# A change to a kernel

A Trainium2 kernel in Tile. Each change is traced through the code before it is run; then its result is given, and at the end why.

## The inputs

From the reference program:

~~~python
D_MODEL = 2048
BATCH = 1
SEQ = 256
DEPTH = 1
DEC_BATCH = 8
DEC_SEQ = 8
PAST_LEN = 2048
PAGE_SIZE = 128
D_A = D_MODEL
D_B = D_MODEL
CONV_A_WIDTH = 3
CONV_B_WIDTH = 31
D_FF = ((8 * D_MODEL // 3 + 255) // 256) * 256
RMS_EPS = 1e-6
LN_EPS = 1e-5
IN_SPLITS = [D_A, 2 * D_A, 3 * D_A, 3 * D_A + D_B, 3 * D_A + 2 * D_B, 3 * D_A + 2 * D_B + D_MODEL]
N_IN = 3 * D_A + 2 * D_B + 2 * D_MODEL
kernel_name = "hybrid_shortconv_conformerconv_decode_step"
_drawn_inputs = setup_inputs
def setup_inputs(seed: int = 0) -> dict:
    key = jax.random.key(seed)
    ks = jax.random.split(key, 20)
    f32 = jnp.float32
    nrm = lambda k, shape, scale: jax.random.normal(k, shape, f32) * scale
    return {
        "x_prompt": nrm(ks[0], (BATCH, SEQ, D_MODEL), 1.0),
        "x_sample": nrm(ks[1], (DEC_BATCH, DEC_SEQ, D_MODEL), 1.0),
        "state_conv_a": nrm(ks[2], (DEPTH, DEC_BATCH, CONV_A_WIDTH - 1, D_A), 0.5),
        "state_conv_b": nrm(ks[3], (DEPTH, DEC_BATCH, CONV_B_WIDTH - 1, D_B), 0.5),
        "norm_mix_g": 1.0 + nrm(ks[4], (DEPTH, D_MODEL), 0.02),
        "w_in": nrm(ks[5], (DEPTH, D_MODEL, N_IN), D_MODEL ** -0.5),
        "conv_a_w": nrm(ks[6], (DEPTH, CONV_A_WIDTH, D_A), CONV_A_WIDTH ** -0.5),
        "w_out_a": nrm(ks[7], (DEPTH, D_A, D_MODEL), D_A ** -0.5),
        "conv_b_w": nrm(ks[8], (DEPTH, CONV_B_WIDTH, D_B), CONV_B_WIDTH ** -0.5),
        "conv_b_bias": nrm(ks[9], (DEPTH, D_B), 0.02),
        "ln_b_g": 1.0 + nrm(ks[10], (DEPTH, D_B), 0.02),
        "ln_b_b": nrm(ks[11], (DEPTH, D_B), 0.02),
        "w_out_b": nrm(ks[12], (DEPTH, D_B, D_MODEL), D_B ** -0.5),
        "w_o": nrm(ks[13], (DEPTH, D_MODEL, D_MODEL), D_MODEL ** -0.5),
        "norm_ffn_g": 1.0 + nrm(ks[14], (DEPTH, D_MODEL), 0.02),
        "w_gate": nrm(ks[15], (DEPTH, D_MODEL, D_FF), D_MODEL ** -0.5),
        "w_up": nrm(ks[16], (DEPTH, D_MODEL, D_FF), D_MODEL ** -0.5),
        "w_down": nrm(ks[17], (DEPTH, D_FF, D_MODEL), D_FF ** -0.5),
        "final_norm_g": 1.0 + nrm(ks[18], (D_MODEL,), 0.02),
    }
def setup_inputs(seed=0):
    import zlib
    import numpy as np
    out = dict(_drawn_inputs(seed))
    spreads = {}
    factors = {'conv_b_bias': 4.284,
     'ln_b_g': 7.909,
     'ln_b_b': 8.0,
     'norm_ffn_g': 4.273,
     'final_norm_g': 2.845}
    for name, (base, spread) in spreads.items():
        noise = np.random.default_rng([zlib.crc32(name.encode()), seed]).standard_normal(out[name].shape)
        drawn = base * np.exp(spread * noise) if base else spread * noise
        out[name] = __import__('jax').numpy.asarray(drawn.astype(out[name].dtype))
    for name, factor in factors.items():
        out[name] = (out[name] * factor).astype(out[name].dtype)
    return out
~~~

## The kernel

This version passes the check below.

~~~python
from contextlib import ExitStack
import concourse.bass as bass
import concourse.tile as tile
from concourse import mybir
from concourse.masks import make_identity
from concourse._compat import with_exitstack
F32 = mybir.dt.float32
F32R = mybir.dt.float32r
I32 = mybir.dt.int32
AF = mybir.ActivationFunctionType
ALU = mybir.AluOpType
PSUM = bass.MemoryType.PSUM
P = 128
D = 2048
NC = D // P
T = 320
TP = 256
SB, SS = 8, 8
TS = SB * SS
WA, WB = 3, 31
DFF = 5632
NF = DFF // P
RMS_EPS = 1e-6
LN_EPS = 1e-5
KP = 4
NB = 256
RAW_BUFS = 5
SPL_BUFS = 3
SLOTS = 100
DMA_AHEAD = 4
SPL_AHEAD = 2
@with_exitstack
def trunk_kernel(ctx: ExitStack, tc: tile.TileContext, a):
    nc = tc.nc
    ve, ac, te = nc.vector, nc.scalar, nc.tensor
    const = ctx.enter_context(tc.tile_pool(name="const", bufs=1))
    io = ctx.enter_context(tc.tile_pool(name="io", bufs=3))
    wp = ctx.enter_context(tc.tile_pool(name="wp", bufs=SPL_BUFS))
    cp = ctx.enter_context(tc.tile_pool(name="cp", bufs=SLOTS))
    sm = ctx.enter_context(tc.tile_pool(name="sm", bufs=1))
    ps_acc = ctx.enter_context(tc.tile_pool(name="ps_acc", bufs=6, space=PSUM))
    ps_t = ctx.enter_context(tc.tile_pool(name="ps_t", bufs=2, space=PSUM))
    uid = [0]
    def nm(s):
        uid[0] += 1
        return f"{s}_{uid[0]}"
    def slot(s, dt=F32, shape=(P, T)):
        return cp.tile(list(shape), dt, tag="c", name=nm(s))
    def iot(s, rows=P):
        return io.tile([rows, D], F32, tag="io", name=nm(s))
    def pst(s, shape=(P, 512)):
        return ps_t.tile(list(shape), F32, tag="t", name=nm(s))
    xv = [a["x_prompt"][0, 0:P], a["x_prompt"][0, P:TP], a["x_sample"].rearrange("b t d -> (b t) d")]
    blk = [(0, P), (P, P), (2 * P, TS)]
    HD = D // 2
    xt = [iot("xt") for _ in range(3)]
    def load_x(half):
        hs = slice(half * HD, (half + 1) * HD)
        for i in range(3):
            nc.sync.dma_start(out=xt[i][: blk[i][1], hs], in_=xv[i][:, hs])
    grow = const.tile([NC, P], F32, name="grow")
    nc.scalar.dma_start(out=grow, in_=a["norm_mix_g"].rearrange("o (c p) -> (o c) p", p=P))
    load_x(0)
    ident = const.tile([P, P], F32, name="ident")
    make_identity(nc, ident)
    ones = const.tile([P, P], F32, name="ones")
    nc.gpsimd.memset(ones, 1.0)
    warm = const.tile([P, 1], F32, name="warm")
    ac.activation(out=warm, in_=ones[:, 0:1], func=AF.Sigmoid)
    gmix = const.tile([P, NC], F32, name="gmix")
    pp = pst("pp")
    te.transpose(out=pp[:, 0:NC], in_=grow, identity=ident[:NC, :NC])
    ve.tensor_copy(out=gmix, in_=pp[:, 0:NC])
    prow = const.tile([P, 5, P], F32, name="prow")
    prm = const.tile([P, 5 * P], F32, name="prm")
    def load_params():
        r0 = 16
        for n, rows in (("norm_ffn_g", 16), ("conv_b_bias", 16), ("ln_b_g", 16), ("ln_b_b", 16)):
            nc.sync.dma_start(out=prow[r0 : r0 + rows, 0, :], in_=a[n].rearrange("o (c p) -> (o c) p", p=P))
            r0 += rows
        nc.sync.dma_start(out=prow[0:16, 0, :], in_=a["final_norm_g"].rearrange("(c p) -> c p", p=P))
        nc.sync.dma_start(out=prow[80:128, 0, :], in_=a["conv_a_w"].rearrange("o j (c p) -> (o j c) p", p=P))
        cbv = a["conv_b_w"].rearrange("o j (c p) -> (o j c) p", p=P)
        nc.sync.dma_start(out=prow[:, 1:4, :], in_=cbv[0:384].rearrange("(t q) p -> q t p", q=P))
        nc.sync.dma_start(out=prow[0:112, 4, :], in_=cbv[384:496])
        pp = pst("pp")
        for t in range(4):
            te.transpose(out=pp[:, t * P : (t + 1) * P], in_=prow[:, t, :], identity=ident)
        ve.tensor_copy(out=prm[:, 0:512], in_=pp)
        pp = pst("pp")
        te.transpose(out=pp[:, 0:112], in_=prow[0:112, 4, :], identity=ident[:112, :112])
        ve.tensor_copy(out=prm[:, 512:624], in_=pp[:, 0:112])
    def col(i):
        return prm[:, i : i + 1]
    g_mix = lambda c: gmix[:, c : c + 1]
    g_fin = lambda c: col(c)
    g_ffn = lambda c: col(16 + c)
    b_cb = lambda c: col(32 + c)
    g_ln = lambda c: col(48 + c)
    b_ln = lambda c: col(64 + c)
    w_ca = lambda j, c: col(80 + j * 16 + c)
    w_cb = lambda j, c: col(128 + j * 16 + c)
    pieces = []
    units = []
    def unit(w, n0, k0, nk, acts, post):
        u = {"post": post, "acts": acts, "nk": nk, "pieces": []}
        for k in range(0, nk, KP):
            q = {"w": w, "n0": n0, "k0": k0 + k, "ka": k, "n": min(KP, nk - k)}
            u["pieces"].append(len(pieces))
            pieces.append(q)
        units.append(u)
    nload = [0]
    nsplit = [0]
    def load_to(i):
        while nload[0] <= min(i, len(pieces) - 1):
            q = pieces[nload[0]]
            n = q["n"]
            r = wp.tile([P, KP, NB], F32, tag="raw", bufs=RAW_BUFS, name=nm("raw"))
            nc.sync.dma_start(
                out=r[:, :n, :],
                in_=q["w"][q["k0"] * P : (q["k0"] + n) * P, q["n0"] : q["n0"] + NB].rearrange("(k p) n -> p k n", p=P),
            )
            q["raw"] = r
            nload[0] += 1
    def split_to(i):
        while nsplit[0] <= min(i, len(pieces) - 1):
            q = pieces[nsplit[0]]
            load_to(nsplit[0])
            n = q["n"]
            h = wp.tile([P, KP, NB], F32R, tag="whi", name=nm("whi"))
            l = wp.tile([P, KP, NB], F32R, tag="wlo", name=nm("wlo"))
            ac.copy(out=h[:, :n, :], in_=q["raw"][:, :n, :])
            ve.tensor_tensor(out=l[:, :n, :], in0=q["raw"][:, :n, :], in1=h[:, :n, :].bitcast(F32), op=ALU.subtract)
            q["hi"], q["lo"] = h, l
            nsplit[0] += 1
    bg = []
    def pump(us):
        while bg and us > 0:
            c, f = bg.pop(0)
            f()
            us -= c
    def drain():
        pump(1e9)
    def run(u, budget, pre=None, ahead=SPL_AHEAD, outer=False):
        acc = [ps_acc.tile([P, 512], F32, tag="acc", name=nm("acc")) for _ in range(2)]
        hi, lo = u["acts"]()
        nk = u["nk"]
        def prod(q, k, j):
            kk = q["ka"] + k
            wh = q["hi"][:, k, j * P : (j + 1) * P]
            wl = q["lo"][:, k, j * P : (j + 1) * P]
            o = acc[j][:, :T]
            te.matmul(o, wh, hi[kk], start=(kk == 0), stop=False)
            te.matmul(o, wh, lo[kk], start=False, stop=False)
            te.matmul(o, wl, hi[kk], start=False, stop=(kk == nk - 1))
        for n, pi in enumerate(u["pieces"]):
            load_to(pi + DMA_AHEAD)
            if pre:
                pre(n)
            split_to(pi + ahead)
            q = pieces[pi]
            if not outer:
                for k in range(q["n"]):
                    for j in range(2):
                        prod(q, k, j)
            pump(budget)
        if outer:
            for j in range(2):
                for pi in u["pieces"]:
                    for k in range(pieces[pi]["n"]):
                        prod(pieces[pi], k, j)
                u["post"](acc, j)
        else:
            u["post"](acc)
    def hilo(val, s):
        h = slot(s + "h", F32R)
        l = slot(s + "l", F32R)
        ac.copy(out=h, in_=val)
        ve.tensor_tensor(out=l, in0=val, in1=h.bitcast(F32), op=ALU.subtract)
        return h, l
    def rsqrt(v, y, t, shape):
        s = tuple(slice(0, x) for x in shape)
        vv, yy, tt = v[s], y[s], t[s]
        ve.tensor_scalar(out=tt.bitcast(I32), in0=vv.bitcast(I32), scalar1=1, scalar2=None, op0=ALU.logical_shift_right)
        ve.tensor_scalar(
            out=yy.bitcast(I32), in0=tt.bitcast(I32), scalar1=-1.0, scalar2=float(0x5F3759DF), op0=ALU.mult, op1=ALU.add
        )
        for _ in range(3):
            ve.tensor_tensor(out=tt, in0=yy, in1=vv, op=ALU.mult)
            ve.scalar_tensor_tensor(out=tt, in0=tt, scalar=-0.5, in1=yy, op0=ALU.mult, op1=ALU.mult)
            ve.scalar_tensor_tensor(out=yy, in0=tt, scalar=1.5, in1=yy, op0=ALU.add, op1=ALU.mult)
    def csum(dst, src, c):
        if c == 0:
            ve.tensor_copy(out=dst, in_=src)
        else:
            ve.tensor_tensor(out=dst, in0=dst, in1=src, op=ALU.add)
    xs = tc.dram_tile([NC, P, T], F32, name="x_scratch")
    ss = sm.tile([P, 3], F32, name="ss")
    ss2 = sm.tile([P, 3], F32, name="ss2")
    rst = sm.tile([P, 3], F32, name="rst")
    rtmp = sm.tile([P, 3], F32, name="rtmp")
    rb = sm.tile([P, T], F32, name="rb")
    ve.memset(ss, 1.0)
    ve.memset(ss2, 1.0)
    xc = [None] * NC
    r_hi, r_lo = [None] * NC, [None] * NC
    h_hi, h_lo = [None] * NC, [None] * NC
    def x_chunk(c):
        px = ps_acc.tile([P, 512], F32, tag="acc", name=nm("px"))
        for i, (t0, n) in enumerate(blk):
            te.transpose(out=px[:, t0 : t0 + n], in_=xt[i][:n, c * P : (c + 1) * P], identity=ident[:n, :n])
        r_hi[c] = slot("rh", F32R)
        r_lo[c] = slot("rl", F32R)
        ac.activation(out=r_hi[c], in_=px[:, :T], func=AF.Copy, scale=g_mix(c))
        ve.scalar_tensor_tensor(
            out=r_lo[c], in0=px[:, :T], scalar=g_mix(c), in1=r_hi[c].bitcast(F32), op0=ALU.mult, op1=ALU.subtract
        )
        xc[c] = slot("xc")
        if c % 2:
            ve.tensor_copy(out=xc[c], in_=px[:, :T])
        else:
            ac.copy(out=xc[c], in_=px[:, :T])
    def x_stat():
        for i, (_, n) in enumerate(blk):
            j1 = wp.tile([P, HD], F32, tag="raw", bufs=RAW_BUFS, name=nm("junk"))
            j2 = wp.tile([P, HD], F32, tag="raw", bufs=RAW_BUFS, name=nm("junk"))
            ac.activation(out=j1[:n, :], in_=xt[i][:n, 0:HD], func=AF.Square, accum_out=ss[:n, i : i + 1])
            ve.scalar_tensor_tensor(
                out=j2[:n, :], in0=xt[i][:n, HD:D], scalar=1.0, in1=xt[i][:n, HD:D],
                op0=ALU.mult, op1=ALU.mult, accum_out=ss2[:n, i : i + 1],
            )
        ve.tensor_tensor(out=ss, in0=ss, in1=ss2, op=ALU.add)
        ve.tensor_scalar(out=ss, in0=ss, scalar1=1.0 / D, scalar2=RMS_EPS, op0=ALU.mult, op1=ALU.add)
        rsqrt(ss, rst, rtmp, (P, 3))
        rps = pst("rps")
        for i, (t0, n) in enumerate(blk):
            dg = slot("dg", shape=(P, P))
            ve.tensor_scalar(out=dg[:n, :n], in0=ident[:n, :n], scalar1=rst[:n, i : i + 1], scalar2=None, op0=ALU.mult)
            te.matmul(rps[:, t0 : t0 + n], ones[:n, :], dg[:n, :n], start=(i == 0), stop=(i == 2), skip_group_check=True)
        ve.tensor_copy(out=rb, in_=rps[:, :T])
    def x_norm(c):
        nc.sync.dma_start(out=xs[c], in_=xc[c])
        hr = slot("hr")
        ve.scalar_tensor_tensor(out=hr, in0=xc[c], scalar=g_mix(c), in1=rb, op0=ALU.mult, op1=ALU.mult)
        h_hi[c], h_lo[c] = hilo(hr, "h")
    acts_r = lambda: (r_hi, r_lo)
    acts_h = lambda: (h_hi, h_lo)
    lnacc = sm.tile([P, T], F32, name="lnacc")
    stb = []
    def load_states():
        sbv = a["state_conv_b"].rearrange("o b j d -> (o b j) d")
        for i in range(2):
            t = iot("stb", 120)
            nc.sync.dma_start(out=t, in_=sbv[i * 120 : (i + 1) * 120])
            stb.append(t)
    def states_through():
        nc.sync.dma_start(out=a["new_b_s"][0, :, 0 : WB - 1 - SS, :], in_=a["state_conv_b"][0, :, SS : WB - 1, :])
    w_in = a["w_in"][0]
    O_B, O_C, O_V, O_GA, O_GB, O_SA, O_SB = (i * D for i in range(7))
    cb = [None] * NC
    sg = {}
    ex = [None] * NC
    def conv_b_tasks(c, up, ext):
        tasks = []
        def first():
            cb[c] = slot("cb")
            ac.activation(out=cb[c], in_=up, func=AF.Identity, scale=w_cb(WB - 1, c), bias=b_cb(c))
        def tap(j):
            s = WB - 1 - j
            o = cb[c][:, s:TP]
            ve.scalar_tensor_tensor(out=o, in0=up[:, 0 : TP - s], scalar=w_cb(j, c), in1=o, op0=ALU.mult, op1=ALU.add)
            o = cb[c][:, TP:T].rearrange("p (b t) -> p b t", b=SB)
            ve.scalar_tensor_tensor(out=o, in0=ext[:, :, j : j + SS], scalar=w_cb(j, c), in1=o, op0=ALU.mult, op1=ALU.add)
        tasks.append((0.1, first))
        for j in range(WB - 2, -1, -1):
            tasks.append((0.45, lambda j=j: tap(j)))
        tasks.append((0.4, lambda: csum(lnacc, cb[c], c)))
        return tasks
    def post_gb(b, raw):
        def f(acc):
            if b == 0:
                x_stat()
                load_states()
                load_params()
            for j in range(2):
                s = slot("sg")
                if raw:
                    ve.tensor_tensor(out=s, in0=acc[j][:, :T], in1=rb, op=ALU.mult)
                    ac.activation(out=s, in_=s, func=AF.Sigmoid)
                else:
                    ac.activation(out=s, in_=acc[j][:, :T], func=AF.Sigmoid)
                sg[2 * b + j] = s
                c = 2 * b + j
                pt = pst("sT")
                for i in range(2):
                    te.transpose(out=pt[:, i * 120 : (i + 1) * 120], in_=stb[i][:, c * P : (c + 1) * P], identity=ident[:120, :120])
                ex[c] = slot("ext", shape=(P, SB, WB - 1 + SS))
                ac.copy(out=ex[c][:, :, 0 : WB - 1], in_=pt[:, 0:240].rearrange("p (b j) -> p b j", b=SB))
        return f
    def post_ga(b, raw):
        def f(acc):
            uo = slot("uo", shape=(WB - 1 + TS, NB))
            for j in range(2):
                c = 2 * b + j
                up = slot("up")
                ext = ex[c]
                ve.tensor_tensor(out=up, in0=acc[j][:, :T], in1=sg.pop(c), op=ALU.mult)
                if raw:
                    ve.tensor_tensor(out=up, in0=up, in1=rb, op=ALU.mult)
                ac.copy(out=ext[:, :, WB - 1 :], in_=up[:, TP:T].rearrange("p (b t) -> p b t", b=SB))
                pt = pst("uT")
                te.transpose(out=pt[: WB - 1 + TS, 0:P], in_=up[:, TP - (WB - 1) : T], identity=ident)
                ac.copy(out=uo[:, j * P : (j + 1) * P], in_=pt[: WB - 1 + TS, 0:P])
                bg.extend(conv_b_tasks(c, up, ext))
            cs = slice(b * NB, (b + 1) * NB)
            nc.sync.dma_start(out=a["new_b_p"][0, 0, :, cs], in_=uo[: WB - 1])
            nc.sync.dma_start(out=a["new_b_s"][0, :, WB - 1 - SS : WB - 1, cs], in_=uo[WB - 1 :])
        return f
    csb = {}
    cva = {}
    sta = []
    a_hi, a_lo = [None] * NC, [None] * NC
    def post_c(b):
        def f(acc):
            if not sta:
                t = iot("sta", 16)
                nc.scalar.dma_start(out=t, in_=a["state_conv_a"].rearrange("o b j d -> (o b j) d"))
                sta.append(t)
            for j in range(2):
                s = slot("cs")
                ac.copy(out=s, in_=acc[j][:, :T])
                csb[2 * b + j] = s
        return f
    def post_v(b):
        def f(acc):
            vo = slot("vo", shape=(18, NB))
            for j in range(2):
                c = 2 * b + j
                cvp = slot("cvp")
                cve = slot("cve", shape=(P, SB, WA - 1 + SS))
                pt = pst("aT")
                te.transpose(out=pt[:, 0:16], in_=sta[0][:16, c * P : (c + 1) * P], identity=ident[:16, :16])
                ac.copy(out=cve[:, :, 0 : WA - 1], in_=pt[:, 0:16].rearrange("p (b j) -> p b j", b=SB))
                ve.tensor_tensor(out=cvp, in0=acc[j][:, :T], in1=csb.pop(c), op=ALU.mult)
                ac.copy(out=cve[:, :, WA - 1 :], in_=cvp[:, TP:T].rearrange("p (b t) -> p b t", b=SB))
                cvl = slot("cvl", shape=(P, 18))
                ac.copy(
                    out=cvl.rearrange("p (i t) -> p i t", t=2),
                    in_=cvp[:, TP - SS : T].rearrange("p (i t) -> p i t", t=SS)[:, :, SS - 2 :],
                )
                pt = pst("vT")
                te.transpose(out=pt[:18, 0:P], in_=cvl, identity=ident)
                ac.copy(out=vo[:, j * P : (j + 1) * P], in_=pt[:18, 0:P])
                o = slot("ca")
                os_ = o[:, TP:T].rearrange("p (b t) -> p b t", b=SB)
                ac.activation(out=o, in_=cvp, func=AF.Copy, scale=w_ca(2, c))
                for t in (1, 0):
                    s_ = WA - 1 - t
                    oo = o[:, s_:TP]
                    ve.scalar_tensor_tensor(out=oo, in0=cvp[:, 0 : TP - s_], scalar=w_ca(t, c), in1=oo, op0=ALU.mult, op1=ALU.add)
                    ve.scalar_tensor_tensor(out=os_, in0=cve[:, :, t : t + SS], scalar=w_ca(t, c), in1=os_, op0=ALU.mult, op1=ALU.add)
                cva[c] = o
            cs = slice(b * NB, (b + 1) * NB)
            nc.sync.dma_start(out=a["new_a_p"][0, 0, :, cs], in_=vo[:2])
            nc.sync.dma_start(out=a["new_a_s"][0, :, :, cs], in_=vo[2:])
        return f
    def post_b(b):
        def f(acc):
            for j in range(2):
                c = 2 * b + j
                v = slot("av")
                ve.tensor_tensor(out=v, in0=acc[j][:, :T], in1=cva.pop(c), op=ALU.mult)
                a_hi[c], a_lo[c] = hilo(v, "a")
        return f
    mu = rb
    lnv = sm.tile([P, T], F32, name="lnv")
    lnr = sm.tile([P, T], F32, name="lnr")
    lnt = sm.tile([P, T], F32, name="lnt")
    z_hi, z_lo = [None] * NC, [None] * NC
    def ln_tasks():
        tasks = []
        def mean():
            p = pst("mu")
            te.matmul(p[:, :T], ones, lnacc, start=True, stop=True)
            ve.tensor_scalar(out=mu, in0=p[:, :T], scalar1=1.0 / D, scalar2=None, op0=ALU.mult)
        tasks.append((0.5, mean))
        def center(c):
            ve.tensor_tensor(out=cb[c], in0=cb[c], in1=mu, op=ALU.subtract)
            q = slot("sq")
            ac.activation(out=q, in_=cb[c], func=AF.Square)
            csum(lnacc, q, c)
        for c in range(NC):
            tasks.append((0.8, lambda c=c: center(c)))
        def var():
            p = pst("var")
            te.matmul(p[:, :T], ones, lnacc, start=True, stop=True)
            ve.tensor_scalar(out=lnv, in0=p[:, :T], scalar1=1.0 / D, scalar2=LN_EPS, op0=ALU.mult, op1=ALU.add)
            rsqrt(lnv, lnr, lnt, (P, T))
        tasks.append((5.0, var))
        def norm(c):
            z = cb[c]
            ve.tensor_tensor(out=z, in0=z, in1=lnr, op=ALU.mult)
            s = slot("sz")
            ac.activation(out=s, in_=z, func=AF.Sigmoid, scale=g_ln(c), bias=b_ln(c))
            ve.tensor_scalar(out=z, in0=z, scalar1=g_ln(c), scalar2=b_ln(c), op0=ALU.mult, op1=ALU.add)
            ve.tensor_tensor(out=z, in0=z, in1=s, op=ALU.mult)
        for c in range(NC):
            tasks.append((1.1, lambda c=c: norm(c)))
        return tasks
    def zsplit(c):
        z_hi[c], z_lo[c] = hilo(cb[c], "z")
    gts = {}
    m_a = [None] * NC
    m_hi, m_lo = [None] * NC, [None] * NC
    def post_gate(b):
        def f(acc):
            for j in range(2):
                s = slot("gt")
                ac.activation(out=s, in_=acc[j][:, :T], func=AF.Sigmoid)
                gts[2 * b + j] = s
        return f
    def post_ya(b):
        def f(acc):
            for j in range(2):
                c = 2 * b + j
                m_a[c] = slot("ma")
                ve.tensor_tensor(out=m_a[c], in0=acc[j][:, :T], in1=gts.pop(c), op=ALU.mult)
        return f
    def post_yb(b):
        def f(acc):
            for j in range(2):
                c = 2 * b + j
                t = slot("mt")
                ve.tensor_tensor(out=t, in0=acc[j][:, :T], in1=gts.pop(c), op=ALU.mult)
                ve.tensor_tensor(out=t, in0=t, in1=m_a[c], op=ALU.add)
                m_hi[c], m_lo[c] = hilo(t, "m")
        return f
    x2 = [None] * NC
    g_hi, g_lo = [None] * NC, [None] * NC
    facc, rf = lnacc, lnr
    def post_o(b):
        def f(acc):
            for j in range(2):
                c = 2 * b + j
                xr = slot("xr")
                nc.sync.dma_start(out=xr, in_=xs[c])
                x2[c] = slot("x2")
                ve.tensor_tensor(out=x2[c], in0=acc[j][:, :T], in1=xr, op=ALU.add)
                h = slot("gh", F32R)
                l = slot("gl", F32R)
                ac.activation(out=h, in_=x2[c], func=AF.Copy, scale=g_ffn(c))
                ve.scalar_tensor_tensor(out=l, in0=x2[c], scalar=g_ffn(c), in1=h.bitcast(F32), op0=ALU.mult, op1=ALU.subtract)
                g_hi[c], g_lo[c] = h, l
                q = slot("sq")
                ac.activation(out=q, in_=x2[c], func=AF.Square)
                csum(facc, q, c)
        return f
    def ffn_stat():
        p = pst("fv")
        te.matmul(p[:, :T], ones, facc, start=True, stop=True)
        ve.tensor_scalar(out=lnv, in0=p[:, :T], scalar1=1.0 / D, scalar2=RMS_EPS, op0=ALU.mult, op1=ALU.add)
        rsqrt(lnv, rf, lnt, (P, T))
    f_hi, f_lo = [None] * NF, [None] * NF
    fp = {}
    def post_g(f0):
        def f(acc):
            for j in range(2):
                t = slot("ft")
                s = slot("fs")
                ve.tensor_tensor(out=t, in0=acc[j][:, :T], in1=rf, op=ALU.mult)
                ac.activation(out=s, in_=t, func=AF.Sigmoid)
                ve.tensor_tensor(out=t, in0=t, in1=s, op=ALU.mult)
                ve.tensor_tensor(out=t, in0=t, in1=rf, op=ALU.mult)
                fp[f0 + j] = t
        return f
    def post_u(f0):
        def f(acc):
            for j in range(2):
                t = fp.pop(f0 + j)
                ve.tensor_tensor(out=t, in0=acc[j][:, :T], in1=t, op=ALU.mult)
                f_hi[f0 + j], f_lo[f0 + j] = hilo(t, "f")
        return f
    def post_d1(b):
        def f(acc):
            for j in range(2):
                c = 2 * b + j
                ve.tensor_tensor(out=x2[c], in0=acc[j][:, :T], in1=x2[c], op=ALU.add)
        return f
    yt = []
    pv = []
    outs = [a["y_prompt"][0, 0:P], a["y_prompt"][0, P:TP], a["y_sample"].rearrange("b t d -> (b t) d")]
    def tok_sum(src, first, last):
        for i, (t0, n) in enumerate(blk):
            te.matmul(pv[0][:n, i : i + 1], src[:, t0 : t0 + n], ones[:, 0:1], start=(first and i == 0), stop=last, skip_group_check=True)
    def last_chunk(acc, c):
        x3 = x2[c]
        ve.tensor_tensor(out=x3, in0=acc[:, :T], in1=x3, op=ALU.add)
        xg = slot("xg")
        q = slot("sq")
        ac.activation(out=q, in_=x3, func=AF.Square)
        ve.tensor_scalar(out=xg, in0=x3, scalar1=g_fin(c), scalar2=None, op0=ALU.mult)
        return xg, q
    def post_d2(b):
        def f(acc, only=None):
            if not yt:
                yt.extend(iot("yt") for _ in range(3))
            for j in range(2) if only is None else (only,):
                c = 2 * b + j
                xg, q = last_chunk(acc[j], c)
                fin = c == NC - 1
                if fin:
                    pv.append(pst("pv"))
                    tok_sum(facc, True, False)
                    tok_sum(q, False, True)
                else:
                    csum(facc, q, c)
                pa = ps_acc.tile([P, 512], F32, tag="acc", name=nm("ya"))
                for i, (t0, n) in enumerate(blk):
                    te.transpose(out=pa[:n, i * P : (i + 1) * P], in_=xg[:, t0 : t0 + n], identity=ident)
                if fin:
                    finish(pa)
                else:
                    cs = slice(c * P, (c + 1) * P)
                    ac.copy(out=yt[0][:, cs], in_=pa[:, 0:P])
                    ac.copy(out=yt[1][:, cs], in_=pa[:, P : 2 * P])
                    ac.copy(out=yt[2][:TS, cs], in_=pa[:TS, 2 * P : 3 * P])
        return f
    def finish(pa):
        p = pv[0]
        ve.tensor_scalar(out=ss[:, 0:2], in0=p[:, 0:2], scalar1=1.0 / D, scalar2=RMS_EPS, op0=ALU.mult, op1=ALU.add)
        ve.tensor_scalar(out=ss[:TS, 2:3], in0=p[:TS, 2:3], scalar1=1.0 / D, scalar2=RMS_EPS, op0=ALU.mult, op1=ALU.add)
        rsqrt(ss, rst, rtmp, (P, 3))
        for i, (_, n) in enumerate(blk):
            r = rst[:n, i : i + 1]
            for h in range(2):
                lo_, hi_ = h * HD, h * HD + HD - h * P
                md = lo_ + 640
                ve.tensor_scalar(out=yt[i][:n, lo_:md], in0=yt[i][:n, lo_:md], scalar1=r, scalar2=None, op0=ALU.mult)
                ac.activation(out=yt[i][:n, md:hi_], in_=yt[i][:n, md:hi_], func=AF.Copy, scale=r)
                if h:
                    ve.tensor_scalar(out=yt[i][:n, hi_:D], in0=pa[:n, i * P : (i + 1) * P], scalar1=r, scalar2=None, op0=ALU.mult)
                nc.sync.dma_start(out=outs[i][:, h * HD : (h + 1) * HD], in_=yt[i][:n, h * HD : (h + 1) * HD])
    wg, wu, wd = a["w_gate"][0], a["w_up"][0], a["w_down"][0]
    seq = []
    def add(w, n0, k0, nk, acts, post, budget, **kw):
        unit(w, n0, k0, nk, acts, post)
        seq.append((len(units) - 1, budget, kw))
    def mark(f):
        seq.append((f, 0, None))
    def pre_x(n):
        for c in range(4 * n, 4 * n + 4):
            x_chunk(c)
    def pre_h(base):
        def f(n):
            c = base + 2 * n
            if 0 <= c < NC:
                x_norm(c)
                x_norm(c + 1)
        return f
    BG1, BG2, BG3 = 1.15, 1.15, 1.5
    for b in range(NC // 2):
        raw = b < 2
        acts = acts_r if raw else acts_h
        kg = {"pre": pre_x, "ahead": 1} if b == 0 else {"pre": pre_h(8)} if b == 1 else {}
        ka = {"pre": pre_h(0)} if b == 0 else {}
        add(w_in, O_GB + b * NB, 0, NC, acts, post_gb(b, raw), BG1, **kg)
        add(w_in, O_GA + b * NB, 0, NC, acts, post_ga(b, raw), BG1, **ka)
    mark(states_through)
    for b in range(NC // 2):
        add(w_in, O_C + b * NB, 0, NC, acts_h, post_c(b), BG2)
        add(w_in, O_V + b * NB, 0, NC, acts_h, post_v(b), BG2)
        add(w_in, O_B + b * NB, 0, NC, acts_h, post_b(b), BG2)
    mark(lambda: bg.extend(ln_tasks()))
    for b in range(NC // 2):
        add(w_in, O_SA + b * NB, 0, NC, acts_h, post_gate(b), BG3)
        add(a["w_out_a"][0], b * NB, 0, NC, lambda: (a_hi, a_lo), post_ya(b), BG3)
    mark(drain)
    mark(lambda: bg.extend((0.4, lambda c=c: zsplit(c)) for c in range(NC)))
    for b in range(NC // 2):
        add(w_in, O_SB + b * NB, 0, NC, acts_h, post_gate(b), BG3)
    mark(drain)
    for b in range(NC // 2):
        add(a["w_out_b"][0], b * NB, 0, NC, lambda: (z_hi, z_lo), post_yb(b), 0)
    for b in range(NC // 2):
        add(a["w_o"][0], b * NB, 0, NC, lambda: (m_hi, m_lo), post_o(b), 0)
    mark(ffn_stat)
    HF = NF // 2
    for half in range(2):
        for b in range(HF // 2):
            f0 = half * HF + 2 * b
            add(wg, f0 * P, 0, NC, lambda: (g_hi, g_lo), post_g(f0), 0)
            add(wu, f0 * P, 0, NC, lambda: (g_hi, g_lo), post_u(f0), 0)
        acts = lambda half=half: (f_hi[half * HF : (half + 1) * HF], f_lo[half * HF : (half + 1) * HF])
        for b in range(NC // 2):
            add(wd, b * NB, half * HF, HF, acts, (post_d2 if half else post_d1)(b), 0)
    load_to(0)
    load_x(1)
    load_to(2)
    split_to(0)
    for what, budget, kw in seq:
        if callable(what):
            what()
        else:
            run(units[what], budget, **kw)
_INS = [
    "x_prompt", "x_sample", "state_conv_a", "state_conv_b", "norm_mix_g", "w_in", "conv_a_w", "w_out_a",
    "conv_b_w", "conv_b_bias", "ln_b_g", "ln_b_b", "w_out_b", "w_o", "norm_ffn_g", "w_gate", "w_up", "w_down",
    "final_norm_g",
]
_OUTS = [
    ("y_prompt", (1, TP, D)),
    ("y_sample", (SB, SS, D)),
    ("new_a_p", (1, 1, WA - 1, D)),
    ("new_b_p", (1, 1, WB - 1, D)),
    ("new_a_s", (1, SB, WA - 1, D)),
    ("new_b_s", (1, SB, WB - 1, D)),
]
def kernel(**inputs):
    import numpy as _np
    import concourse.bacc as _bacc
    import concourse.tile as _tile
    from concourse import mybir as _mybir
    from concourse.bass_utils import run_bass_kernel_spmd as _run
    nc = _bacc.Bacc("TRN2", target_bir_lowering=False, num_devices=1)
    arrays, args = {}, {}
    for name in _INS:
        x = _np.ascontiguousarray(inputs[name])
        arrays[f"in_{name}"] = x
        args[name] = nc.dram_tensor(f"in_{name}", x.shape, _mybir.dt.from_np(x.dtype), kind="ExternalInput").ap()
    for name, shape in _OUTS:
        args[name] = nc.dram_tensor(f"out_{name}", shape, F32, kind="ExternalOutput").ap()
    with _tile.TileContext(nc) as tc:
        trunk_kernel(tc, args)
    r = _run(nc, [arrays], core_ids=[0])
    return tuple(r.results[0][f"out_{name}"] for name, _ in _OUTS)
~~~

## The check

Each version is built for the chip and then run in the instruction-level simulator with its race detector on. The run must end, and the outputs must be finite and agree with the reference within bounds. A version can fail by a data race, a semaphore race, a deadlock, NaN or inf, wrong values, a read of memory that it has not written, or a refusal by the build. The simulator fills memory that was never written with NaN and refuses most reads of bytes that still belong to an earlier tile. Tile gives a tile its slot at its first write; tiles of one tag take their slots in the order in which the code first writes them, while other ready work may be reordered; a deadlock over slots is found when the kernel is built.

## Change 1, to the kernel above

~~~diff
--- before.py
+++ after.py
@@ -133,6 +133,11 @@
             ve.tensor_tensor(out=l[:, :n, :], in0=q["raw"][:, :n, :], in1=h[:, :n, :].bitcast(F32), op=ALU.subtract)
             q["hi"], q["lo"] = h, l
             nsplit[0] += 1
+    late = []
+    def flush_late():
+        for f in late:
+            f()
+        late.clear()
     bg = []
     def pump(us):
         while bg and us > 0:
@@ -163,8 +168,11 @@
                 for k in range(q["n"]):
                     for j in range(2):
                         prod(q, k, j)
+            if n == 0:
+                flush_late()
             pump(budget)
         if outer:
+            flush_late()
             for j in range(2):
                 for pi in u["pieces"]:
                     for k in range(pieces[pi]["n"]):
@@ -514,17 +522,22 @@
                     tok_sum(q, False, True)
                 else:
                     csum(facc, q, c)
-                pa = ps_acc.tile([P, 512], F32, tag="acc", name=nm("ya"))
-                for i, (t0, n) in enumerate(blk):
-                    te.transpose(out=pa[:n, i * P : (i + 1) * P], in_=xg[:, t0 : t0 + n], identity=ident)
                 if fin:
-                    finish(pa)
+                    finish(to_rows(xg))
                 else:
-                    cs = slice(c * P, (c + 1) * P)
-                    ac.copy(out=yt[0][:, cs], in_=pa[:, 0:P])
-                    ac.copy(out=yt[1][:, cs], in_=pa[:, P : 2 * P])
-                    ac.copy(out=yt[2][:TS, cs], in_=pa[:TS, 2 * P : 3 * P])
-        return f
+                    late.append(lambda c=c, xg=xg: rows_out(c, xg))
+        return f
+    def to_rows(xg):
+        pa = pst("ya")
+        for i, (t0, n) in enumerate(blk):
+            te.transpose(out=pa[:n, i * P : (i + 1) * P], in_=xg[:, t0 : t0 + n], identity=ident)
+        return pa
+    def rows_out(c, xg):
+        pa = to_rows(xg)
+        cs = slice(c * P, (c + 1) * P)
+        ac.copy(out=yt[0][:, cs], in_=pa[:, 0:P])
+        ac.copy(out=yt[1][:, cs], in_=pa[:, P : 2 * P])
+        ac.copy(out=yt[2][:TS, cs], in_=pa[:TS, 2 * P : 3 * P])
     def finish(pa):
         p = pv[0]
         ve.tensor_scalar(out=ss[:, 0:2], in0=p[:, 0:2], scalar1=1.0 / D, scalar2=RMS_EPS, op0=ALU.mult, op1=ALU.add)
@@ -592,7 +605,7 @@
             add(wu, f0 * P, 0, NC, lambda: (g_hi, g_lo), post_u(f0), 0)
         acts = lambda half=half: (f_hi[half * HF : (half + 1) * HF], f_lo[half * HF : (half + 1) * HF])
         for b in range(NC // 2):
-            add(wd, b * NB, half * HF, HF, acts, (post_d2 if half else post_d1)(b), 0)
+            add(wd, b * NB, half * HF, HF, acts, (post_d2 if half else post_d1)(b), 0, outer=half == 1 and b == NC // 2 - 1)
     load_to(0)
     load_x(1)
     load_to(2)
@@ -629,7 +642,7 @@
         args[name] = nc.dram_tensor(f"in_{name}", x.shape, _mybir.dt.from_np(x.dtype), kind="ExternalInput").ap()
     for name, shape in _OUTS:
         args[name] = nc.dram_tensor(f"out_{name}", shape, F32, kind="ExternalOutput").ap()
-    with _tile.TileContext(nc) as tc:
+    with _tile.TileContext(nc, schedule_with_timeline_sim=True) as tc:
         trunk_kernel(tc, args)
     r = _run(nc, [arrays], core_ids=[0])
     return tuple(r.results[0][f"out_{name}"] for name, _ in _OUTS)
~~~

### Trace

1. The diff, hunk by hunk.
 - It adds the list `late` and `flush_late()`, which is host-side bookkeeping.
 - `run` calls `flush_late()` after piece 0 of each unit, and once more on entering the `outer` branch.
 - `post_d2` no longer transposes chunks at once. The last chunk calls `finish(to_rows(xg))`, and the others append `rows_out` to `late`. The row tile moves from tag `acc` (6 banks) to tag `t` in `ps_t` (2 banks).
 - The last unit of the second half of the FFN down projection (`half == 1`, b = 7) receives `outer=True`. This touches tags `raw`, `whi`, `wlo` and `acc`.
 - `TileContext` receives `schedule_with_timeline_sim=True`.

2. Names and signatures. `to_rows` and `rows_out` are defined after `post_d2`, in the same enclosing function. They are called only when `seq` runs, so the closures resolve. `outer` is an existing argument of `run`, and `**kw` delivers it. `u["post"](acc, j)` reaches `f(acc, only=None)`, where `(only,)` selects a single j. For the last unit that post is `post_d2`, so the two-argument call is legal.

3. The timeline flag. No printed line shows what `schedule_with_timeline_sim` does, and the Trainium skill does not say. It supports no finding.

4. Are the operands of `to_rows` legal? `pst("ya")` is [128, 512] F32, one 2 KiB bank. The three transposes write columns 0:128, 128:256 and 256:384, the last on 64 partitions. The identity is 128 by 128 and `in_` is [128, n]. Nothing accumulates there. The copies read the 64 or 128 rows that were written. The geometry is unchanged from the old `pa`.

5. Do two `t` banks suffice? In `post_d2` for c = 15, `pv` takes one and `ya` takes the other. `finish` reads both, and no third `t` tile is requested after them. Each earlier `rows_out` tile is released after its three ACT copies. The tag has no cycle of its own.

6. Deferred flush for ordinary units. Unit b = 0 of `post_d2` appends c = 0 and 1. Unit b = 1 flushes them after its piece 0 matmuls. `xg` is a `cp` slot and is held slightly longer, with two chunks outstanding at a time. Unit b = 6 appends c = 12 and 13, and the last unit flushes them at n = 0. These columns are written before `finish`.

7. The last unit in `outer` mode, by count. HF = NF // 2 = 22 chunks and KP = 4, so `range(0, 22, 4)` gives 0, 4, 8, 12, 16, 20: six pieces, the last with n = 2. Call them p0 to p5. The piece loop runs `split_to(pi + ahead)` with ahead = 2, and `if not outer` skips every `prod`. So the loop creates the splits through p5 without tracing one matmul of this unit.

8. How many slots do those splits have? `wp` has `bufs=SPL_BUFS`, which is 3, and `h = wp.tile([P, KP, NB], F32R, tag="whi", ...)` gives no override; neither does `wlo`. Only `raw` has 5. Through the first trips:
 - p0 and p1 were split by look-ahead during the previous unit.
 - p2 is split at n = 0, taking the third slot once earlier pieces are released.
 - p3 is requested at n = 1, when p0, p1 and p2 occupy all three slots.
 - p4 and p5 follow at n = 2 and n = 3. At n = 4 and 5 the index is clipped to the last piece.

9. Could p3 take p0's slot by reordering? A slot is freed when all accessors of its tile are done. The last accessors of p0's `whi` are its `prod` matmuls, now traced in the outer branch: `for j in range(2): for pi in u["pieces"]: ... prod(pieces[pi], k, j)`. p0 is read for j = 0 and again for j = 1. The j = 1 reads of p0 come after the j = 0 reads of p1 through p5 on the TensorE queue.

10. Does anything let TensorE run p0's j = 1 matmuls before p3's j = 0 matmuls? The two j groups write different tiles, `acc[0]` and `acc[1]`, so the accumulators alone do not force the order. The release nevertheless needs j = 1 on p0, p1 or p2. Before it in program order stands `u["post"](acc, 0)`, which needs p3 to p5. If the scheduler reordered ready matmuls, j = 1 on p0 could in principle be issued early. That hinges on whether the ready-work heap moves it, so this part needs a sharper test.

11. The sharper test. `kk == 0` starts `acc[1]`, and that tile was called before the piece loop. It is allocated at its first write. Tiles of one tag are first written in code order, and `acc[0]` precedes `acc[1]`, which does not block. In engine program order, however, the cycle is: p3's `ac.copy` waits for p0's release; the release waits for p0's j = 1 matmuls; those stand behind p3's j = 0 matmuls in the PE stream; those wait for p3's copy. Only full hoisting of j = 1 over stalled earlier matmuls on the same engine would break it. In the passing code, pieces are consumed for both j before the next are needed, so three slots were enough there.

12. Chunk 14. `flush_late()` in the outer branch stands before `for j`. At j = 0 the post appends c = 14 to `late`. At j = 1 c = 15 goes directly to `finish`. No flush stands between or after, so `yt[i][:, 1792:1920]` has no writer.
 - In `finish` for h = 1, md = 1664 and hi_ = 1920.
 - `ac.activation(out=yt[i][:n, md:hi_], in_=yt[i][:n, md:hi_], ...)` reads columns 1792:1920 of bytes this tile never wrote.

13. Weighing. Six split pieces against three slots, all held until the second j pass, form a slot cycle that building would expose before any simulation. The unwritten columns of chunk 14 are certain on any schedule that does complete, and would show only when the simulator runs. The slot cycle depends on the scheduler keeping TensorE's traced order, which is the likelier case. The forecast is a deadlock at the build, with the unwritten read as the fallback.

Verdict before the run: it deadlocks (chance of passing: 2 in 100).

### Result

The version read memory that it had not written, or went out of bounds.

~~~text
RuntimeError: Attempt to read data for sbuf tensor yt_2747_19933 (id: 2415) accessed memory that's potentially conflicting with
  - xt_1_76 (line 50, id: 6)
  - stb_99_446 (line 50, id: 100)
~~~

## Trying a fix

Step 12 found this: `yt_2747_19933` (id 2415) is an output row tile whose 1792:1920 stays unwritten, and `xt_1_76` (id 6) and `stb_99_446` (id 100) are earlier tiles of tag `io`, allocated at line 50. Chunk 14 needs a flush between its post and `finish`.

~~~diff
--- before.py
+++ after.py
@@ -178,4 +178,5 @@
                     for k in range(pieces[pi]["n"]):
                         prod(pieces[pi], k, j)
+                    flush_late()
                 u["post"](acc, j)
         else:
~~~

At j = 0 the list is already empty; at j = 1 the flush after the first piece writes chunk 14 for all three row tiles, before `finish` reads them. Tag `t` then sees the chunk 14 tile, `pv` and `ya` over two banks, and the first is freed by its three copies. The failed run already got past the build with six splits over three slots. The remaining risk is that the added transposes disturb that order, which looks small. Chance of passing: 90 in 100.

The patched version passed the check.

The run confirms that chunk 14 needed a flush before `finish`, and that six splits over three slots still build with the added transposes. It does not test other flush places, such as before `u["post"](acc, j)`, and the patched version was not run on a chip. The patch cures the fault: it adds the missing writes and gives up no part of the change. `outer` and the deferral both stay.

## Why change 1 failed

The rule comes from the check: most reads of bytes that still belong to an earlier tile are refused. Before the change, `post_d2` copied each chunk except the last into `yt` as soon as it had transposed it, so every column that `finish` scales in place had been written by then.

A chip would be harmed (not run): by the code, stale state and input bytes would be scaled and sent to the y outputs.

The trace in hindsight. Step 12 reached the cause with the right columns; the ranking in step 13 went wrong, resting on steps 9 to 11. Step 9 placed the j = 1 reads of p0 after the j = 0 reads of p1 through p5 "on the TensorE queue", which is only the order of the trace. Step 11 rightly saw that hoisting j = 1 over stalled matmuls would break the cycle, but the ranking still took TensorE's traced order as the issued order, though step 10 had left that open.

The check states that other ready work may be reordered. The j = 1 matmuls of p0, p1 and p2 write `acc[1]`, need only splits that already hold slots, and do not depend on p3. Issued early, they release p0 to p2 for p3 to p5. The `RuntimeError` is a read in a run, so the build finished without a slot deadlock; the order it chose is not printed, and hoisting is the likely one. Six pieces against three slots is a correct count, but no cycle.

The patched version keeps `outer`, the six pieces and the three slots, and it passed. So that pressure stops neither the build nor the run.

To carry over. When work is deferred to a list, follow the last appended entry to a flush that precedes its reader. Before calling a slot cycle a deadlock in Tile, check whether ready work that is traced later, on the same engine or another, and independent of the stalled piece, could release the slot.
